# A change to a kernel

A Trainium2 kernel in Tile. Each change is traced through the code before it is run; then its result is given, and at the end why.

## The inputs

From the reference program:

~~~python
D_MODEL = 1024
BATCH = 1
SEQ = 1024
DEPTH = 1
DEC_BATCH = 1
DEC_SEQ = 32
PAST_LEN = 1024
CHUNK = 64
D_ATT = D_MODEL // 2
D_SSM = D_MODEL // 2
D_MIX = D_ATT + D_SSM
N_HEADS = D_ATT // 64
HEAD_DIM = 64
SSM_GROUP = 16
N_SSM_GROUPS = D_SSM // SSM_GROUP
STATE_DIM = 64
Q_BLOCK = 128
EPS = 1e-6
D_IN = 4 * D_ATT + 2 * D_SSM
kernel_name = 'hymba_s5_stickbreaking_stream_step'
~~~

The reference program's inputs, by name, type and shape:

~~~text
x_prompt: float32 [1, 1024, 1024]
x_sample: float32 [1, 32, 1024]
cache_k: float32 [1, 1, 1024, 8, 64]
cache_v: float32 [1, 1, 1024, 8, 64]
state_ssm_re: float32 [1, 1, 32, 64]
state_ssm_im: float32 [1, 1, 32, 64]
ln_g: float32 [1, 1024]
w_in: float32 [1, 1024, 3072]
ssm_a_re: float32 [1, 32, 64]
ssm_a_im: float32 [1, 32, 64]
ssm_log_dt: float32 [1, 32]
ssm_b_re: float32 [1, 32, 64, 16]
ssm_b_im: float32 [1, 32, 64, 16]
ssm_c_re: float32 [1, 32, 16, 64]
ssm_c_im: float32 [1, 32, 16, 64]
ssm_d: float32 [1, 512]
w_glu: float32 [1, 512, 512]
b_glu: float32 [1, 512]
g_att: float32 [1, 512]
g_ssm: float32 [1, 512]
w_out: float32 [1, 1024, 1024]
final_g: float32 [1024]
~~~

## The kernel

This version passes the check below. Parts that the changes do not touch are left out, as marked.

~~~python
import math
from contextlib import ExitStack
import concourse.bass as bass
import concourse.tile as tile
from concourse import mybir
from concourse._compat import with_exitstack
F32 = mybir.dt.float32
F32R = mybir.dt.float32r
BF = mybir.dt.bfloat16
I32 = mybir.dt.int32
AF = mybir.ActivationFunctionType
OP = mybir.AluOpType
D = 1024
TP = 1024
TS = 32
T = TP + TS
H = 8
KT = D // 128
EPS = 1e-6
TC = [(0, 256), (256, 384), (640, 416)]
NM = 416
NCH = 133
NB = 134
NK = 25
RSA = (1, 11, 13)
RSW = (14, 6, 6)
RSS = (9, 13, 17)
PST = 34
TMB = 1
WDVE = 1
PAY = 0
WAIT = {"W": 2, "U": 8, "b": 2, "S": 2, "glu": (14, 8, 8), "T": 2, "y": 14}
MAGIC = 12582912.0
TURN = 6.2831845
NEG = -1e30
CW = 1057
RATIO = (1.4, 1.4, 1.4, 1.4, 1.4, 1.4, 1.4, 1.4)
VIRT = 0.0
LAG = 2
DEC = [(2, 0, 3), (3, 0, 3)]
@with_exitstack
def hymba_step(ctx, tc, xT, xn, w_in, ln_g, kcT, vc, w_glu, b_glu, w_out, g_att, g_ssm, final_g,
               prm, h0, bmat, cvec, cbd, dsk, consts_in,
               y_out, kT_out, vT_out, st_out):
    nc = tc.nc
    const = ctx.enter_context(tc.tile_pool(name="const", bufs=1))
    big = ctx.enter_context(tc.tile_pool(name="big", bufs=1))
    wst = ctx.enter_context(tc.tile_pool(name="wst", bufs=2))
    dram = ctx.enter_context(tc.tile_pool(name="dram", bufs=1, space=bass.MemoryType.DRAM))
    psum = ctx.enter_context(tc.tile_pool(name="psum", bufs=1, space=bass.MemoryType.PSUM))
    ctx.enter_context(tc.manual_schedule())
    def pt(tag, n):
        return psum.tile([128, 512], F32, name=tag, tag=tag, bufs=n)
    def p_pj():
        return pt("pj", 2)
    def p_z():
        return pt("z", 2)
    def p_tr():
        return pt("tr", 2)
    def p_pv():
        return pt("pv", 2)
    def act(out, in_, f=AF.Copy, **kw):
        nc.scalar.activation(out, in_, f, **kw)
    def tt(out, a, b, op, eng=None):
        (eng or nc.vector).tensor_tensor(out, a, b, op)
    def ts(out, a, s1, s2, o1, o2=None, eng=None):
        if o2 is None:
            (eng or nc.vector).tensor_scalar(out, a, s1, None, o1)
        else:
            (eng or nc.vector).tensor_scalar(out, a, s1, s2, o1, o2)
    lng = const.tile([128, KT], F32, name="lng")
    nc.sync.dma_start(lng, ln_g)
    xh = big.tile([128, KT, T], F32R, name="xh")
    xl = big.tile([128, KT, T], F32R, name="xl")
    raw_t, hi_t, lo_t = {}, {}, {}
    NWC = 24
    def w_load(ci):
        r = wst.tile([128, KT // 2, 128], F32, name="w_raw")
        nc.scalar.dma_start(r, w_in[ci // 2][:, KT // 2 * (ci % 2):KT // 2 * (ci % 2 + 1)])
        raw_t[ci] = r
    def w_split(ci, eng=None):
        if ci % 2 == 0:
            hi_t[ci // 2] = wst.tile([128, KT, 128], F32R, name="w_hi")
            lo_t[ci // 2] = wst.tile([128, KT, 128], F32R, name="w_lo")
        c = slice(KT // 2 * (ci % 2), KT // 2 * (ci % 2 + 1))
        h, l = hi_t[ci // 2][:, c], lo_t[ci // 2][:, c]
        act(h, raw_t[ci])
        tt(l, raw_t.pop(ci), h, OP.subtract, eng or nc.gpsimd)
    U0, GS0, Q0 = 0, 4, 8
    V, QK, GA = (10, 11, 16, 20), (8, 13, 17, 21), (12, 15, 19, 23)
    ident = const.tile([128, 128], F32, name="ident")
    identb = const.tile([128, 128], BF, name="identb")
    maskb = const.tile([128, 160], BF, name="maskb")
    ones = const.tile([128, 1], F32, name="ones")
    nc.vector.memset(ones, 1.0)
    mhalf = const.tile([128, 1], F32, name="mhalf")
    nc.vector.memset(mhalf, -0.5)
    gatt = const.tile([128, 4], F32, name="gatt")
    gssm = const.tile([128, 4], F32, name="gssm")
    bglu = const.tile([128, 4], F32, name="bglu")
    rsA = const.tile([128, 9], F32, name="rsA")
    rsS = const.tile([128, 9], F32, name="rsS")
    Q = {}
    def open_pair0():
        p0 = ctx.enter_context(tc.tile_pool(name="p0", bufs=1))
        Q["A"] = p0.tile([128, TP], F32R, name="qA")
        Q["K"] = p0.tile([128, TP], F32R, name="kA")
        qB[0] = p0.tile([128, TP], F32R, name="qB0")
        kB[0] = p0.tile([128, TP], F32R, name="kB0")
        kL[0] = p0.tile([128, TP], F32R, name="kL0")
        vS[0] = p0.tile([128, 8, 256], F32R, name="vS0")
        for nm in ("BDh", "BDl"):
            Q[nm] = p0.tile([128, 4, 128], F32R, name=nm)
            nc.gpsimd.memset(Q[nm].bitcast(F32), 0.0)
        Q["KSh"] = p0.tile([128, 4, TS], F32R, name="KSh")
        Q["KSl"] = p0.tile([128, 4, TS], F32R, name="KSl")
        for nm in ("VSh", "VSl"):
            Q[nm] = p0.tile([TS, 4, 128], F32R, name=nm)
        Q["p"] = p0
        Q["sqA"] = p0.tile([128, T], F32, name="sqA")
    qB, kB, kL, vS = {}, {}, {}, {}
    kvst = ctx.enter_context(tc.tile_pool(name="kvst", bufs=2))
    ssm_d = dram.tile([128, 4, T], F32, name="ssm_d")
    att_d = dram.tile([128, 4, T], F32, name="att_d")
    tga_d = dram.tile([128, 4, TP], F32, name="tga_d")
    yp_d = dram.tile([T, D], F32, name="yp_d")
    def rsqrt(out, src, inv_n, t1, t2):
        g = nc.gpsimd
        ts(t1, src, inv_n, EPS, OP.mult, OP.add, g)
        tt(out, t1, mhalf[:t1.shape[0]].to_broadcast(list(t1.shape)), OP.pow, g)
        tt(t2, out, out, OP.mult, g)
        tt(t2, t2, t1, OP.mult, g)
        ts(t2, t2, -0.5, 1.5, OP.mult, OP.add, g)
        tt(out, out, t2, OP.mult, g)
    def sums(rs, sq):
        pp = p_tr()
        s_ = const.tile([128, 9], F32, name="sums")
        a_ = const.tile([128, 9], F32, name="sums1")
        b_ = const.tile([128, 9], F32, name="sums2")
        nc.vector.memset(s_, 1.0)
        for b in range(9):
            n = min(128, T - 128 * b)
            nc.tensor.matmul(pp[:n, b:b + 1], sq[:, 128 * b:128 * b + n], ones,
                             start=True, stop=True)
        nc.vector.tensor_copy(s_[:, 0:8], pp[:, 0:8])
        nc.vector.tensor_copy(s_[0:TS, 8:9], pp[0:TS, 8:9])
        rsqrt(rs, s_, 1.0 / 512, a_, b_)
    s2 = ExitStack()
    ss = s2.enter_context(tc.tile_pool(name="ss", bufs=1))
    pin = ss.tile([128, 3, 16], F32, name="pin")
    nc.sync.dma_start(pin, prm)
    xTr = xT.rearrange("(k p) t -> p k t", p=128)
    rsx = const.tile([128, T], F32, name="rsx")
    xin = tc.tile_pool(name="xin", bufs=1, side="right")
    xp = xin.__enter__()
    xr = {}
    def x_load(i):
        t0, n = TC[i]
        xr[i] = xp.tile([128, KT, n], F32, name=f"xr{i}")
        for k in range(0, KT, 4):
            nc.sync.dma_start(xr[i][:, k:k + 4], xTr[:, k:k + 4, t0:t0 + n])
    def x_split(i, k):
        t0, n = TC[i]
        c = xh[:, k, t0:t0 + n]
        act(c, xr[i][:, k], scale=lng[:, k:k + 1])
        nc.vector.scalar_tensor_tensor(xl[:, k, t0:t0 + n], xr[i][:, k], lng[:, k:k + 1], c,
                                       OP.mult, OP.subtract)
    def x_sq(i):
        act(xr[i], xr[i], AF.Square)
    rsc = const.tile([128, 9], F32, name="rsc")
    rst = const.tile([128, 2, 9], F32, name="rst")
    def x_rs(i):
        t0, n = TC[i]
        sq = xr[i]
        x_sq(i)
        yield RSA[i]
        for h in (4, 2, 1):
            tt(sq[:, 0:h], sq[:, 0:h], sq[:, h:2 * h], OP.add)
            yield 1
        nb = (n + 127) // 128
        b0 = t0 // 128
        yield RSW[i]
        ps = p_tr()
        for b in range(nb):
            m = min(128, n - 128 * b)
            nc.tensor.matmul(ps[:m, b:b + 1], sq[:, 0, 128 * b:128 * b + m], ones, start=True, stop=True)
            if m < 128:
                nc.vector.tensor_copy(rst[:m, 1, b0 + b:b0 + b + 1], ps[:m, b:b + 1])
                nb_ = b
            else:
                nb_ = b + 1
        nc.vector.tensor_copy(rst[:, 1, b0:b0 + nb_], ps[:, :nb_])
        c = slice(b0, b0 + nb)
        rsqrt(rsc[:, c], rst[:, 1, c], 1.0 / D, rst[:, 0, c], rst[:, 1, c])
        yield 6
        pb = p_tr()
        for b in range(nb):
            m = min(128, n - 128 * b)
            nc.tensor.matmul(pb[:, 128 * b:128 * b + m], rsc[:m, b0 + b:b0 + b + 1].to_broadcast([m, 128]),
                             ident[:m, :m], start=True, stop=True)
        act(rsx[:, t0:t0 + n], pb[:, :n])
        done.add(f"rs{i}")
    w0 = ss.tile([128, KT, 128], F32, name="w0", tag="U", bufs=2)
    for h in range(2):
# ... lines 205 to 207 left out
        if h == 0:
            xr[0] = xp.tile([128, KT, n], F32, name="xr0")
# ... lines 210 to 214 left out
    cst = ss.tile([128, 160], F32, name="cst", tag="V", bufs=2)
# ... lines 216 to 218 left out
    nc.sync.dma_start(bglu, b_glu)
    nc.vector.memset(rst[:, 1], 1.0)
    for h in range(2):
        raw_t[h] = w0[:, 4 * h:4 * h + 4]
# ... lines 223 to 230 left out
    def spawn(g):
        tasks.append([0, g])
    def tick():
        now[0] += 1
        for t in list(tasks):
            w = t[0]
            if (w not in done) if isinstance(w, str) else (w > now[0]):
                continue
            try:
                w = next(t[1])
            except StopIteration:
                tasks.remove(t)
                continue
            t[0] = w if isinstance(w, str) else now[0] + w
    def p_c():
        n_b[0] += 1
        return p_pv() if n_b[0] % 3 == 2 else p_pj()
    def after(f, m):
        if m >= 0:
            yield f"{f}{m}"
    n_b = [0]
    later = []
    def run_later():
        for f in list(later):
            f[0] -= 1
        while later and later[0][0] <= 0:
            later.pop(0)[1]()
    def proj(ci, evac, bank=p_pj):
        wh, wl = hi_t.pop(ci), lo_t.pop(ci)
        for i, (t0, n) in enumerate(TC):
            ps = bank()
            for k in range(KT):
# ... lines 263 to 265 left out
                if i < 2 and k == 4 and ci + 1 < NWC:
                    w_split(2 * ci + 2 + i, nc.vector if ci < WDVE else None)
                if k == 1 and i and 2 * ci + 2 + i < 2 * NWC:
                    w_load(2 * ci + 2 + i)
# ... lines 270 to 273 left out
    def scaled(i, t0, n, ps, st):
        o = st.tile([128, NM], F32, name="kv_out")
        tt(o[:, :n], ps[:, :n], rsx[:, t0:t0 + n], OP.mult)
        return o
    def flush():
        while later:
            run_later()
    def split_q(p, st):
        def evac(i, t0, n, ps):
# ... lines 283 to 287 left out
            act(qb[64:128, c], qo[64:128, :m])
            tt(qa[64:128, c], qo[0:64, :m], qa[0:64, c], OP.subtract)
            tt(qb[0:64, c], qo[64:128, :m], qb[64:128, c], OP.subtract)
            if m < n:
                for hh in range(2):
                    r = slice(64 * hh, 64 * hh + 64)
                    s = 32 * (2 * (p % 2) + hh)
                    act(Q["BDh"][r, p, s:s + 32], qo[r, m:n])
                    tt(Q["BDl"][r, p, s:s + 32], qo[r, m:n], Q["BDh"][r, p, s:s + 32], OP.subtract)
        return evac
    def split_k(p, st):
        def evac(i, t0, n, ps):
# ... lines 300 to 302 left out
            nc.sync.dma_start(kT_out[p * 128:(p + 1) * 128, t0:t0 + n], ko[:, :n])
            ka, kb, kl = Q["K"], kB[p % 2], kL[p % 2]
            act(ka[0:64, c], ko[0:64, :m])
            act(kb[64:128, c], ko[64:128, :m])
            tt(kl[0:64, c], ko[0:64, :m], ka[0:64, c], OP.subtract)
            tt(kl[64:128, c], ko[64:128, :m], kb[64:128, c], OP.subtract)
            act(ka[64:128, c], ko[0:64, :m])
            act(kb[0:64, c], ko[64:128, :m])
            if m < n:
                act(Q["KSh"][:, p], ko[:, m:n])
                tt(Q["KSl"][:, p], ko[:, m:n], Q["KSh"][:, p], OP.subtract)
        return evac
    def split_v(p, st):
        def evac(i, t0, n, ps):
            vo = scaled(i, t0, n, ps, st)
            nc.sync.dma_start(vT_out[p * 128:(p + 1) * 128, t0:t0 + n], vo[:, :n])
            def fin():
# ... lines 320 to 328 left out
                if m < n:
                    e = pp[0:TS, nb * 128:(nb + 1) * 128]
                    act(Q["VSh"][:, p], e)
                    tt(Q["VSl"][:, p], e, Q["VSh"][:, p], OP.subtract)
            later.append([5, fin])
        return evac
    def stack_v(dst, src):
        for hh in range(2):
            act(dst[:, :, 192 * hh:192 * hh + 64], src[:, :, 64 * hh:64 * hh + 64])
        for hh in range(2):
            tt(dst[:, :, 64 + 64 * hh:128 + 64 * hh], src[:, :, 64 * hh:64 * hh + 64],
               dst[:, :, 192 * hh:192 * hh + 64], OP.subtract)
    def drain(g):
        for _ in g:
            pass
    def wout_gen():
        for k in range(KT):
            for c in (slice(0, 512), slice(512, 1024)):
                r = wst.tile([128, 512], F32, name="w_raw")
                nc.scalar.dma_start(r, w_out[:, k, c])
                yield 900.0
                act(xh[:, k, c], r)
                tt(xl[:, k, c], r, xh[:, k, c], OP.subtract, nc.gpsimd)
                yield 900.0
    with ExitStack() as s1:
        Y1 = {}
        def open_y1():
            nc.vector.tensor_copy(identb, ident)
            nc.vector.tensor_copy(maskb, cst)
            xin.__exit__(None, None, None)
            y1 = s1.enter_context(tc.tile_pool(name="y1", bufs=1, side="right"))
            Y1["y"] = y1.tile([128, 4, T], F32, name="y_nat")
            Y1["g"] = y1.tile([128, 4, T], F32, name="tgs")
        h0t = ss.tile([128, 2, 16], F32, name="h0t")
        nc.sync.dma_start(h0t, h0)
        bm = ss.tile([128, 2, 16, 16], F32, name="bm", tag="Y")
        nc.sync.dma_start(bm, bmat)
        dst = ss.tile([128, 32], F32, name="dst")
        nc.sync.dma_start(dst, dsk)
        kidx = ss.tile([128, NK], F32, name="kidx")
        nc.sync.dma_start(kidx, consts_in[:, 288:288 + NK])
        P = ss.tile([128, 24, 16], F32, name="P")
        n_p = [0]
        def pv():
            n_p[0] += 1
            return P[:, n_p[0] - 1]
        gp = nc.gpsimd
        def stt(out, a, sc, b_, o1, o2):
            nc.vector.scalar_tensor_tensor(out, a, sc, b_, o1, o2)
        def exp_(out, x, t1, t2):
            ts(t1, x, 1.4426950408889634, MAGIC, OP.mult, OP.add, gp)
            yield PAY
            ts(t1, t1, MAGIC, -126.0, OP.subtract, OP.max, gp)
            yield PAY
            ts(t1, t1, 127.0, None, OP.min, None, gp)
# ... lines 384 to 400 left out
            ki = ss.tile([128, 16], I32, name="ki")
# ... lines 402 to 404 left out
        hpi = ss.tile([128, 1], F32, name="hpi")
        nc.vector.memset(hpi, math.pi / 2)
        def sincos(s_out, c_out, u, t1):
            act(s_out, u, AF.Sin, scale=TURN)
            stt(t1, u, -1.0, u, OP.mult, OP.min)
            act(c_out, t1, AF.Sin, scale=TURN, bias=hpi)
        def cms(ore, oim, ar, ai, br, bi, t, eng=None, conj=False):
            for o, a, b, c, d, f in ((ore, ar, br, ai, bi, conj), (oim, ar, bi, ai, br, not conj)):
                tt(o, a, b, OP.mult, eng)
                yield
                tt(t, c, d, OP.mult, eng)
                yield
                tt(o, o, t, OP.add if f else OP.subtract, eng)
                yield
        def cm(*a):
            for _ in cms(*a):
                pass
        PW = ss.tile([128, 2, 16, 9], F32, name="PW")
        bb = ss.tile([128, 2, 16, 16], F32, name="bb")
        fin = ss.tile([128, 4, 16], F32, name="fin")
        m8, ph, pl, p8 = pv(), pv(), pv(), pv()
        PWn = ss.tile([128, 16, 9], F32, name="PWn")
        are, aim, ldt = pin[:, 0], pin[:, 1], pin[:, 2]
        dt, mag, ang, fr, fi, w1, w2, w3, phi, den, x1, x2, sn, cs_, ar1 = [pv() for _ in range(15)]
        def params_a():
# ... lines 430 to 433 left out
            yield PAY
            ts(w1, w1, MAGIC, None, OP.subtract, None, gp)
            yield PAY
            c1 = 6.28125
# ... lines 438 to 458 left out
            yield PAY
            ts(w1, p8, MAGIC, MAGIC, OP.add, OP.subtract, gp)
            yield PAY
            tt(p8, p8, w1, OP.subtract, gp)
            yield PAY
            ts(ph, p8, MAGIC / 4096, MAGIC / 4096, OP.add, OP.subtract, gp)
            yield PAY
            tt(pl, p8, ph, OP.subtract, gp)
            yield PAY
            gp.memset(PW[:, 0, :, 0:1], 1.0)
            gp.memset(PW[:, 1, :, 0:1], 0.0)
            done.add("pa")
        def params_b():
            tt(x1, are, are, OP.mult)
            tt(x2, aim, aim, OP.mult)
            tt(den, x1, x2, OP.add)
            nc.vector.reciprocal(den, den)
            sincos(sn, cs_, phi, x1)
            tt(PW[:, 0, :, 1], mag, cs_, OP.mult)
            tt(PW[:, 1, :, 1], mag, sn, OP.mult)
        def params_c():
            t9 = ss.tile([128, 16, 8], F32, name="t9", tag="Ms")
            for s in (1, 2, 4):
                br = PW[:, 0, :, s:s + 1].to_broadcast([128, 16, s])
                bi = PW[:, 1, :, s:s + 1].to_broadcast([128, 16, s])
                cm(PW[:, 0, :, s + 1:2 * s + 1], PW[:, 1, :, s + 1:2 * s + 1],
                   PW[:, 0, :, 1:s + 1], PW[:, 1, :, 1:s + 1], br, bi, t9[:, :, :s], gp)
            ts(PWn, PW[:, 1], -1.0, None, OP.mult, None, gp)
        def params_d():
# ... lines 488 to 494 left out
            tt(x1, x1, x2, OP.add)
            tt(x2, sn, cs_, OP.subtract)
            tt(fr, x1, den, OP.mult)
            tt(fi, x2, den, OP.mult)
            tb = ss.tile([128, 16, 16], F32, name="tb", tag="tW")
# ... lines 500 to 504 left out
        M = {m: {} for m in range(4)}
        RT = ss.tile([128, 2, 16, NK], F32, name="RT")
        def angles():
            u = ss.tile([128, 16, NK], F32, name="ang_u", tag="bst")
            v = ss.tile([128, 16, NK], F32, name="ang_v", tag="W")
# ... lines 510 to 513 left out
            yield 1
            ts(v, v, MAGIC, MAGIC, OP.add, OP.subtract)
            yield 1
            tt(u, kb, ph[:, :, None].to_broadcast(sb), OP.mult)
            yield 1
            tt(u, u, v, OP.subtract)
            yield 1
            tt(v, kb, pl[:, :, None].to_broadcast(sb), OP.mult)
# ... lines 522 to 532 left out
        def s_tables(m):
# ... lines 534 to 537 left out
            cb = ss.tile([128, 2, 4, 32], F32, name="cb")
            nc.sync.dma_start(cb, cbd[:, :, g])
            cv = ss.tile([128, 2, 4, 16], F32, name="cv")
# ... lines 541 to 543 left out
            tv = ss.tile([128, 4, 8, 16], F32, name="tV")
            sh = [128, 4, 8, 16]
            yield "pd"
            W = ss.tile([128, 2, 4, 8, 16], F32, name="W")
            t = ss.tile([128, 4, 8, 16], F32, name="tW")
# ... lines 549 to 559 left out
            rot = z["rot"] = ss.tile([128, 2, 4, NB], F32, name="rot", bufs=2)
# ... lines 561 to 567 left out
            dec = z["dec"] = ss.tile([128, 4, NB], F32, name="dec", bufs=2)
# ... lines 569 to 573 left out
            V = z["V"] = ss.tile([128, 2, 4, 8, 16], F32, name="V", bufs=2)
# ... lines 575 to 581 left out
        def s_mats(m):
# ... lines 583 to 587 left out
            WT = ss.tile([128, 2, 4, 128], F32, name="WT")
# ... lines 589 to 602 left out
            Ms = ss.tile([128, 16, 8], F32, name="Ms")
            act(Ms, pm[:, :128].rearrange("p (g c) -> p c g", c=16))
            yield 1
            dd = ss.tile([128, 16, 8], F32, name="dd")
# ... lines 607 to 610 left out
            md = dram.tile([128, 128], F32, name="md", bufs=2)
# ... lines 612 to 615 left out
            Tm = ss.tile([128, 8, 128], F32, name="Tm", bufs=TMB)
# ... lines 617 to 622 left out
        def u_evac(m):
            uj = ss.tile([128, 8, NCH], F32, name="uj", bufs=2)
            nc.gpsimd.memset(uj[:, :, 128:129], 0.0)
            def evac(i, t0, n, ps):
                mm = min(n, TP - t0)
                for a, e, c in ((0, mm, t0 // 8), (mm, n, 129)):
                    if e > a:
                        tt(uj[:, :, c:c + (e - a) // 8], ps[:, a:e].rearrange("p (n j) -> p j n", j=8),
                           rsx[:, t0 + a:t0 + e].rearrange("p (n j) -> p j n", j=8), OP.mult)
                if i == 2:
                    ud = dram.tile([8, 128, NCH], F32, name="ud", bufs=4)
                    nc.sync.dma_start(ud.rearrange("j p n -> p j n"), uj)
                    UD[m] = ud
                    done.add(f"u{m}")
            return evac
        UD = {}
        def u_load(m):
            yield f"u{m}"
            yield from after("Y", m - 2)
            yield 2
            U = ss.tile([128, 8, NCH], F32, name="U", bufs=2)
            nc.sync.dma_start(U, UD[m].rearrange("j (c g) n -> (j c) g n", g=8))
            M[m]["U"] = U
            done.add(f"U{m}")
        def s_states(m):
# ... lines 648 to 654 left out
            b = ss.tile([128, 2, 4, NB], F32, name="bst")
# ... lines 656 to 665 left out
            E = ss.tile([128, 2, 4, NB], F32, name="E")
            t = ss.tile([128, 4, NB], F32, name="st_t")
            n1 = slice(1, NB)
            gp.memset(E[:, :, :, 0:1], 0.0)
            yield f"rot{m}"
            yield WAIT["b"]
            for _ in cms(E[:, 0, :, n1], E[:, 1, :, n1], rot[:, 0, :, n1], rot[:, 1, :, n1],
                         b[:, 0, :, n1], b[:, 1, :, n1], t[:, :, n1], None, True):
                yield 1
            nc.vector.tensor_copy(E[:, :, :, 129], h0t[:, :, 4 * m:4 * m + 4])
# ... lines 676 to 688 left out
        def s_out(m):
# ... lines 690 to 696 left out
            Y = ss.tile([128, 8, NCH], F32, name="Y")
# ... lines 698 to 713 left out
            yd = dram.tile([128, 8, NCH], F32, name="yd", bufs=2)
            nc.sync.dma_start(yd, Y)
            yj = ss.tile([128, 8, NCH], F32, name="yj", tag="uj", bufs=2)
# ... lines 717 to 722 left out
        def gs_evac(m):
            def evac(i, t0, n, ps):
                zo = scaled(i, t0, n, ps, kvst)
                tg = Y1["g"][:, m, t0:t0 + n]
                act(tg, zo[:, :n], AF.Sigmoid)
                tt(tg, tg, zo[:, :n], OP.mult)
            return evac
        ev = {}
        def at_step(slot, k, f, *a):
            ev.setdefault((slot, k), []).append((f, a))
        def slot(i, g):
            for k, _ in enumerate(g):
                tick()
                for f, a in ev.pop((i, k), []):
                    f(*a)
            assert not [e for e in ev if e[0] == i], ev
# ... lines 739 to 754 left out
        def open_glu():
# ... lines 756 to 759 left out
            gl = s1.enter_context(tc.tile_pool(name="gl", bufs=1, side="right"))
            G["p"] = gl
            Y1["sq"] = gl.tile([128, T], F32, name="sqS")
            G["h"] = gl.tile([128, 4, 512], F32R, name="wgh")
            G["l"] = gl.tile([128, 4, 512], F32R, name="wgl")
            ra = gl.tile([128, 3, 512], F32, name="wgra", tag="yh")
            rb = gl.tile([128, 1, 512], F32, name="wgrb", tag="yl")
# ... lines 767 to 769 left out
            for k in range(4):
                r = ra[:, k] if k < 3 else rb[:, 0]
                act(G["h"][:, k], r)
                tt(G["l"][:, k], r, G["h"][:, k], OP.subtract)
                yield 1
            done.add("G")
        def lag(f):
            def g(i, *a):
                yield f"rs{i}"
                f(i, *a)
            return lambda *a: spawn(g(*a))
        G = {}
        YH = {}
        def glu_y(i):
            t0, n = TC[i]
            gl = G["p"]
            yh = gl.tile([128, 4, NM], F32R, name="yh")
            yl = gl.tile([128, 4, NM], F32R, name="yl")
            act(yh[:, :, :n], Y1["y"][:, :, t0:t0 + n])
            tt(yl[:, :, :n], Y1["y"][:, :, t0:t0 + n], yh[:, :, :n], OP.subtract)
            YH[i] = yh, yl
        def glu(i):
            yield "G" if i == 0 else f"glu{i - 1}"
            glu_y(i)
            yield WAIT["glu"][i]
            t0, n = TC[i]
            yh, yl = YH[i]
            for m in range(4):
# ... lines 798 to 802 left out
                sg = G["p"].tile([128, NM], F32, name="sg", bufs=2)
# ... lines 804 to 807 left out
                if m == 0:
                    act(sq, yv, AF.Square)
                else:
                    act(sg[:, :n], yv, AF.Square)
                    tt(sq, sq, sg[:, :n], OP.add, nc.gpsimd)
                yield 2
            done.add(f"glu{i}")
        def ssm_gate():
            yield "glu2"
            for m in range(4):
                yv = Y1["y"][:, m]
                nc.vector.scalar_tensor_tensor(yv, yv, gssm[:, m:m + 1], Y1["g"][:, m], OP.mult, OP.mult)
                nc.sync.dma_start(ssm_d[:, m], yv)
                yield 2
            sums(rsS, Y1["sq"])
        at_step(6, 0, spawn, open_glu())
        for i in range(3):
            at_step(6, 0, spawn, glu(i))
        at_step(6, 0, spawn, ssm_gate())
        def until(f):
            while f not in done:
                assert tasks
                tick()
        b0 = iter((p_z, p_z, p_pv))
        slot(0, proj(U0, lag(u_evac(0)), lambda: next(b0)()))
        for m in range(1, 4):
            slot(m, proj(U0 + m, lag(u_evac(m)) if m == 1 else u_evac(m), p_c))
        for m in range(4):
            slot(4 + m, proj(GS0 + m, gs_evac(m), p_c))
# ... lines 837 to 839 left out
        slot(10, proj(V[0], split_v(0, kvst)))
        while tasks:
            tick()
        flush()
    s3 = ctx.enter_context(ExitStack())
    at = s3.enter_context(tc.tile_pool(name="at", bufs=1))
    qB[1] = at.tile([128, TP], F32R, name="qB1")
    kB[1] = at.tile([128, TP], F32R, name="kB1")
    kL[1] = at.tile([128, TP], F32R, name="kL1")
    vS[1] = at.tile([128, 8, 256], F32R, name="vS1")
    NC_ = 2
    cbuf = [at.tile([128, CW], F32, name=f"cb{i}") for i in range(NC_)]
    for c in cbuf:
        nc.vector.memset(c[:, CW - 1:CW], 1.0)
    n_c = [0]
    attT = {}
    flags = set()
    ratio = [1.0]
    attS = at.tile([128, 4, TS], F32, name="attS")
    tgaS = at.tile([128, 4, TS], F32, name="tgaS")
    tga = {}
    SC = 1.0 / 8.0
    def z_tile(mms, width, dst, mask):
        ps = p_z()
        for i, (a, b, nn) in enumerate(mms):
            nc.tensor.matmul(ps[:, :nn], a, b, start=(i == 0), stop=(i == len(mms) - 1 and mask is None))
        if mask is not None:
            nc.tensor.matmul(ps[:, width - mask.shape[1]:width], identb, mask, start=False, stop=True)
        act(dst[0], ps[:, :width], AF.Sigmoid, scale=-SC)
        act(dst[1], ps[:, :width], AF.Sigmoid, scale=SC)
    def beta(n):
        if n <= 512:
            return at.tile([128, 512], F32, name="betaS", bufs=2)
        return at.tile([128, CW - 1], F32, name="betaL", bufs=4)
    def c_tile():
        n_c[0] += 1
        return cbuf[n_c[0] % NC_]
    def s1_unit(p, h, j, out):
        q = Q["A"] if h == 0 else qB[p % 2]
        k = Q["K"] if h == 0 else kB[p % 2]
        r = slice(64 * h, 64 * h + 64)
        nm = 256 * (j + 1)
        fin = None
        for t in (2 * j, 2 * j + 1):
            n = 128 * (t + 1)
            c, be = c_tile(), beta(n if t % 2 else n + 128)
            out.append(be)
            o = CW - 1 - n
            qs = slice(128 * t, 128 * t + 128)
            for s0 in range(0, nm, 512):
                e = min(s0 + 512, nm)
                w = min(e, n) - s0
                mms = [(q[:, qs], k[:, s0:e], e - s0), (q[r, qs], kL[p % 2][r, s0:e], e - s0)]
                z_tile(mms, w, (c[:, o + s0:o + s0 + w], be[:, s0:s0 + w]),
                       maskb[:, 0:128] if s0 + w == n else None)
                if fin is not None:
                    s1_fin(*fin)
                    fin = None
                yield 2 * (e - s0 + 6) / 2.4 + 55
            fin = c, be, n
        s1_fin(*fin)
    def s1_fin(c, be, n):
        o = CW - 1 - n
        cc = c[:, o:CW - 1]
        nc.vector.tensor_tensor_scan(cc[:, ::-1], cc[:, ::-1], cc[:, ::-1], 1.0, OP.mult, OP.bypass)
        tt(be[:, :n], be[:, :n], c[:, o + 1:CW], OP.mult)
    pvq = []
    n_w = [0]
    def pop_pv():
        _, c, f = pvq.pop(0)
        f()
        return c
    def push_pv(ids, cost, f):
        pvq.append((min(ids), cost, f))
        c = 0.0
        while len(pvq) > LAG:
            c += pop_pv()
        return c
    def w_tiles():
        n_w[0] += 1
        while any(i <= n_w[0] - 3 for i, _, _ in pvq):
            pop_pv()
        return (at.tile([128, 512], F32R, name="wth", bufs=3), at.tile([128, 512], F32R, name="wtl", bufs=3))
    def wt_split(pp, c0, n, nk=128):
        wh, wl = w_tiles()
        if c0:
            for w in (wh, wl):
                nc.gpsimd.memset(w[:, 0:c0].bitcast(F32), 0.0)
        act(wh[:nk, c0:n], pp[:nk, c0:n])
        tt(wl[:nk, c0:n], pp[:nk, c0:n], wh[:nk, c0:n], OP.subtract)
        return wh, wl
    def s3_unit(p, h, j, ba, bb_):
        nblk = 2 * (j + 1)
        vs = vS[p % 2]
        st = {"n": 0}
        if h == 1:
            tg = at.tile([128, 256], F32, name="tg", bufs=2)
            nc.sync.dma_start(tg, tga_d[:, p, 256 * j:256 * j + 256])
        def pv_mm(blocks, wh, wl):
            def f():
                if st["n"] == 0:
                    st["ps"] = p_pv()
                for kb, c0 in blocks:
                    for w in (wh, wl):
                        nc.tensor.matmul(st["ps"][:, 0:256], vs[:, kb, 128 * h:128 * h + 128], w[:, c0:c0 + 256],
                                         start=(st["n"] == 0), stop=(st["n"] == 2 * nblk - 1))
                        st["n"] += 1
                if st["n"] == 2 * nblk:
                    end()
            return f
        def end():
            if h == 0:
                attT[p, j] = at.tile([128, 256], F32, name="attT", bufs=5)
            a = attT[p, j]
            main = slice(64 * h, 64 * h + 64)
            oth = slice(64 - 64 * h, 128 - 64 * h)
            ps = st["ps"]
            act(a[main], ps[oth, 0:256])
            tt(a[main], ps[main, 0:256], a[main], OP.add)
            if h == 1:
                c = slice(256 * j, 256 * j + 256)
                add_sq(p, c, a)
                nc.vector.scalar_tensor_tensor(a, a, gatt[:, p:p + 1], tg, OP.mult, OP.mult)
                nc.sync.dma_start(att_d[:, p, c], a)
                if j == 1:
                    flags.add(f"att{p}")
        for kp in range(j + 1):
            last = kp == j
            k0, k1 = 2 * kp, 2 * kp + 1
            if last:
                lay = [(bb_, k1, 128), (ba, k0, 256), (bb_, k0, 384)]
                blocks = [(k1, 0), (k0, 256)]
            else:
                lay = [(ba, k0, 0), (bb_, k0, 128), (ba, k1, 256), (bb_, k1, 384)]
                blocks = [(k0, 0), (k1, 256)]
            pp = p_tr()
            for b, kb, c0 in lay:
                nc.tensor.transpose(pp[:, c0:c0 + 128], b[:, 128 * kb:128 * kb + 128], ident)
            wh, wl = wt_split(pp, 128 if last else 0, 512)
            yield 121 * len(lay)
            yield push_pv([n_w[0]], 4 * 262 / 2.4, pv_mm(blocks, wh, wl))
    def chain(*gs):
        for g in gs:
            r = yield from g
        return r
    kraw = {}
    def k_load(qd, i):
        p = 2 * qd + i % 2
        kraw[i] = at.tile([128, 512], F32, name="kc_raw")
        nc.sync.dma_start(kraw[i], kcT[p * 128:(p + 1) * 128, 512 * (i // 2):512 * (i // 2) + 512])
    def v_load(qd, i):
        kraw[i] = at.tile([128, 2, 256], F32, name="kc_raw")
        nc.sync.dma_start(kraw[i], vc[256 * i:256 * i + 256, 256 * qd:256 * qd + 256]
                          .rearrange("(b k) c -> k b c", k=128))
    def decode_s1(qd, out):
        c, be = c_tile(), beta(CW - 1)
        out.append(be)
        for i in range(4):
            p = 2 * qd + i % 2
            kh, kl = w_tiles()
            kr = kraw.pop(i)
            act(kh, kr)
            tt(kl, kr, kh, OP.subtract)
            if i < 3:
                k_load(qd, i + 1)
            else:
                v_load(qd, 0)
            yield 400.0
            if i % 2 == 0:
                ps = p_z()
            bh, bl = Q["BDh"][:, p], Q["BDl"][:, p]
            for n, (a, b) in enumerate(((bh, kh), (bl, kh), (bh, kl))):
                nc.tensor.matmul(ps, a, b, start=(i % 2 == 0 and n == 0), stop=(i % 2 == 1 and n == 2))
            if i % 2:
                sg = slice(512 * (i // 2), 512 * (i // 2) + 512)
                act(c[:, sg], ps, AF.Sigmoid, scale=-SC)
                act(be[:, sg], ps, AF.Sigmoid, scale=SC)
            yield 3 * 216.0
        mms = []
        for p in (2 * qd, 2 * qd + 1):
            bh, bl, kh, kl = Q["BDh"][:, p], Q["BDl"][:, p], Q["KSh"][:, p], Q["KSl"][:, p]
            mms += [(bh, kh, 32), (bl, kh, 32), (bh, kl, 32)]
        z_tile(mms, 32, (c[:, 1024:1056], be[:, 1024:1056]), maskb[:, 128:160])
        yield 7 * 55.0
        s1_fin(c, be, CW - 1)
    def decode_s3(qd, be):
        st = {"n": 0}
        def mm(blocks, wh, wl, vh, vl, nk, last=False):
            def f():
                if st["n"] == 0:
                    st["ps"] = p_pv()
                for i, b in enumerate(blocks):
                    ws = slice(128 * b, 128 * b + 128)
                    for n, (w, v) in enumerate(((wh, vh), (wl, vh), (wh, vl))):
                        nc.tensor.matmul(st["ps"][:, 0:256], w[0:nk, ws], v[0:nk, 256 * i:256 * i + 256],
                                         start=(st["n"] == 0), stop=(last and n == 2))
                        st["n"] += 1
                if last:
                    R = kvst.tile([128, NM], F32, name="kv_out")
                    for i in range(4):
                        r = slice(32 * i, 32 * i + 32)
                        act(R[r, 0:64], st["ps"][r, 64 * i:64 * i + 64])
                    st["R"] = R
            return f
        def end():
            pp = p_tr()
            nc.tensor.transpose(pp[0:64, 0:128], st["R"][:, 0:64], ident)
            pr = pp[0:64, 0:128].rearrange("p (a h q) -> p h a q", h=2, q=32)
            for h in range(2):
                act(attS[64 * h:64 * h + 64, 2 * qd:2 * qd + 2], pr[:, h])
            for p in (2 * qd, 2 * qd + 1):
                a = attS[:, p]
                add_sq(p, slice(TP, T), a)
                nc.vector.scalar_tensor_tensor(a, a, gatt[:, p:p + 1], tgaS[:, p], OP.mult, OP.mult)
                nc.sync.dma_start(att_d[:, p, TP:T], a)
            flags.add(f"dec{qd}")
        for g in range(3):
            nb = 4 if g < 2 else 1
            nk = 128 if g < 2 else TS
            pp = p_tr()
            for b in range(nb):
                k0 = 512 * g + 128 * b
                nc.tensor.transpose(pp[0:nk, b * 128:b * 128 + 128], be[:, k0:k0 + nk], ident)
            wh, wl = wt_split(pp, 0, 128 * nb, nk=nk)
            idw = n_w[0]
            yield 121.0 * nb
            if g == 2:
                q2 = slice(2 * qd, 2 * qd + 2)
                yield push_pv([idw], 3 * 110.0, mm([0], wh, wl, Q["VSh"][:, q2].rearrange("p a c -> p (a c)"),
                                                   Q["VSl"][:, q2].rearrange("p a c -> p (a c)"), TS, True))
                break
            for i in (2 * g, 2 * g + 1):
                vh, vl = w_tiles()
                vr = kraw.pop(i).rearrange("p b c -> p (b c)")
                act(vh, vr)
                tt(vl, vr, vh, OP.subtract)
                if i < 3:
                    v_load(qd, i + 1)
                yield 400.0
                yield push_pv([idw, n_w[0]], 6 * 110.0, mm([2 * (i % 2), 2 * (i % 2) + 1], wh, wl, vh, vl, 128))
        yield push_pv([1 << 30], 150.0, end)
    def pipeline():
        units = []
        for p in range(4):
            for h in range(2):
                for j in (3, 0, 2, 1):
                    units.append((p, h, j))
                    if (p, h, j) in DEC:
                        units.append(("dec", DEC.index((p, h, j))))
        live = []
        def tail(u, out):
            if u[0] == "dec":
                yield from decode_s3(u[1], out[0])
            else:
                yield from s3_unit(*u, *out)
        for i, u in enumerate(units + [None, None]):
            out = []
            if u is None:
                first = iter(())
                n1 = 0
            elif u[0] == "dec":
                first = decode_s1(u[1], out)
                n1 = 9
            else:
                p, h, j = u
                if (h, j) == (0, 3):
                    yield f"qkv{p}"
                ratio[0] = RATIO[2 * p + h]
                first = s1_unit(p, h, j, out)
                n1 = 2 * (1 + j // 2)
            second, n3 = iter(()), 0
            if len(live) == 2 or u is None:
                v = live.pop(0)
                second = tail(*v)
                n3 = 13 if v[0][0] == "dec" else 2 * v[0][2] + 2
            if units[i + 1:i + 2] and units[i + 1] and units[i + 1][0] == "dec":
                k_load(units[i + 1][1], 0)
            a = b = 0
            e1 = e3 = False
            yield VIRT
            while not (e1 and e3):
                if not e1 and (e3 or a * n3 <= b * n1):
                    a += 1
                    x = next(first, None)
                    e1 = x is None
                else:
                    b += 1
                    x = next(second, None)
                    e3 = x is None
                if x is not None:
                    yield x
            if u is not None:
                live.append((u, out))
                if u[0] != "dec" and u[1:] == (0, 1):
                    flags.add(f"A{u[0]}")
        while pvq:
            yield pop_pv()
    def add_sq(p, c, a):
        s = Q["sqA"]
        if p == 0:
            tt(s[:, c], a, a, OP.mult, nc.gpsimd)
        else:
            t = kvst.tile([128, NM], F32, name="kv_out")
            n = c.stop - c.start
            tt(t[:, :n], a, a, OP.mult, nc.gpsimd)
            tt(s[:, c], s[:, c], t[:, :n], OP.add, nc.gpsimd)
    def ga_evac(p, st):
        def evac(i, t0, n, ps):
            m = min(n, TP - t0)
            zo = scaled(i, t0, n, ps, st)
            sg = st.tile([128, NM], F32, name="kv_out")
            act(sg[:, :n], zo[:, :n], AF.Sigmoid)
            tt(sg[:, :n], sg[:, :n], zo[:, :n], OP.mult)
            nc.sync.dma_start(tga_d[:, p, t0:t0 + m], sg[:, :m])
            if m < n:
                nc.vector.tensor_copy(tgaS[:, p], sg[:, m:n])
        return evac
    def flag(f):
        flags.add(f)
        yield 0.0
    def need(f):
        yield f
    def weave(main, fill):
# ... lines 1163 to 1178 left out
        for c in main:
            if isinstance(c, str):
                while c not in flags:
                    assert step() is not None, c
                have = 0.0
                continue
            have = min(have + c * ratio[0], 4000.0)
            while have > 0 and not wait[1]:
                d = step()
                if d is None:
                    break
                have -= d
        while not wait[1]:
            assert step() is not None or wait[1]
    def wout_gen(k):
        for c in (slice(0, 512), slice(512, 1024)):
            r = wst.tile([128, 512], F32, name="w_raw")
            nc.scalar.dma_start(r, w_out[:, k, c])
            yield 0.0
            act(xh[:, k, c], r)
            tt(xl[:, k, c], r, xh[:, k, c], OP.subtract, nc.gpsimd if c.start else None)
            yield 0.0
    def blk(b):
        return min(128, T - 128 * b), slice(128 * b, min(T, 128 * b + 128))
    B = {}
    def open_out():
        p0 = Q["p"]
        B["O"] = p0.tile([128, 2, 4, 128], F32, name="O", tag="kL0")
        B["S"] = p0.tile([128, 2, 2, 4, 128], F32R, name="S", tag="vS0")
        B["x"] = [p0.tile([128, D], F32, name=f"x{i}", tag=t) for i, t in enumerate(("qB0", "kB0"))]
        yield 0.0
    def out_load(d, yd, b):
        n, tsl = blk(b)
        nc.sync.dma_start(B["O"][:, b % 2, :, :n], d[:, :, tsl])
        nc.sync.dma_start(B["x"][b % len(B["x"])][:n], yd[tsl])
    def out_split(b):
        n, _ = blk(b)
        o, S = B["O"][:, b % 2, :, :n], B["S"][:, b % 2]
        act(S[:, 0, :, :n], o)
        tt(S[:, 1, :, :n], o, S[:, 0, :, :n], OP.subtract)
    def out_half(br, rs, b, bank):
        n, _ = blk(b)
        S, x = B["S"][:, b % 2], B["x"][b % len(B["x"])]
        for hf in range(2):
            cs = slice(512 * hf, 512 * hf + 512)
            ps = bank()
            for k in range(4):
                for f, (s_, w) in enumerate(((0, xh), (1, xh), (0, xl))):
                    nc.tensor.matmul(ps[:n], S[:, s_, k, :n], w[:, 4 * br + k, cs],
                                     start=(k == 0 and f == 0), stop=(k == 3 and f == 2))
                yield 3 * 518 / 2.4
            nc.vector.scalar_tensor_tensor(x[:n, cs], ps[:n], rs[:n, b:b + 1], x[:n, cs], OP.mult, OP.add)
# ... lines 1231 to 1254 left out
    weave(pipeline(), chain(*fills))
    sums(rsA, Q["sqA"])
    s3.close()
    with ExitStack() as s4:
        ou = s4.enter_context(tc.tile_pool(name="ou", bufs=1))
        gf = ou.tile([128, D], F32, name="gf")
        nc.sync.dma_start(gf, bass.AP(tensor=final_g.tensor, offset=final_g.offset, ap=[[0, 128], [1, D]]))
        B["x"] = B["x"] + [ou.tile([128, D], F32, name=f"x{i}") for i in (2, 3)]
        B["O"] = ou.tile([128, 2, 4, 128], F32, name="O")
# ... lines 1264 to 1267 left out
        def bank():
            n_o[0] += 1
            return p_z() if n_o[0] % 2 else p_pj()
        for b in range(9):
            n, tsl = blk(b)
# ... lines 1273 to 1278 left out
            s2_ = ou.tile([128, 4], F32, name="s2_", bufs=2)
            sq = ou.tile([128, D], F32, name="sqy", bufs=2)
# ... lines 1281 to 1284 left out
def _layout(i):
    import numpy as np
    f = np.float32
    A = {k: np.asarray(v) for k, v in i.items()}
# ... lines 1289 to 1295 left out
    for p in range(1, 4):
        order += [c(v, 1), c(ga, 0)] if p == 1 else [c(ga, p - 1), c(v, p)]
        order += [c(q, p), c(k, p)]
    order += [c(ga, 3)]
# ... lines 1300 to 1331 left out
_OUTS = [("y_out", (T, D)), ("kT_out", (512, T)), ("vT_out", (512, T)), ("st_out", (128, 4, 16))]
def kernel(**inputs):
# ... lines 1334 to 1338 left out
    for name, a in _layout(inputs).items():
        a = np.ascontiguousarray(a)
        arrays[f"in_{name}"] = a
        args.append(nc.dram_tensor(f"in_{name}", a.shape, mybir.dt.from_np(a.dtype), kind="ExternalInput").ap())
    for name, shape in _OUTS:
        args.append(nc.dram_tensor(name, shape, F32, kind="ExternalOutput").ap())
# ... lines 1345 to 1355 left out
~~~

## The check

Each version is built for the chip and then run in the instruction-level simulator with its race detector on. The run must end, and the outputs must be finite and agree with the reference within bounds. A version can fail by a data race, a semaphore race, a deadlock, NaN or inf, wrong values, a read of memory that it has not written, or a refusal by the build. The simulator fills memory that was never written with NaN and refuses most reads of bytes that still belong to an earlier tile. Tile gives a tile its slot at its first write; tiles of one tag take their slots in the order in which the code first writes them, while other ready work may be reordered; a deadlock over slots is found when the kernel is built.

## Change 1, to the kernel above

~~~diff
--- before.py
+++ after.py
@@ -37,6 +37,7 @@
 RATIO = (1.4, 1.4, 1.4, 1.4, 1.4, 1.4, 1.4, 1.4)
 VIRT = 0.0
 LAG = 2
+DY = 1500.0
 DEC = [(2, 0, 3), (3, 0, 3)]
 @with_exitstack
 def hymba_step(ctx, tc, xT, xn, w_in, ln_g, kcT, vc, w_glu, b_glu, w_out, g_att, g_ssm, final_g,
@@ -134,9 +135,7 @@
         tt(out, out, t2, OP.mult, g)
     def sums(rs, sq):
         pp = p_tr()
-        s_ = const.tile([128, 9], F32, name="sums")
-        a_ = const.tile([128, 9], F32, name="sums1")
-        b_ = const.tile([128, 9], F32, name="sums2")
+        s_, a_, b_ = rsc, rst[:, 0], rst[:, 1]
         nc.vector.memset(s_, 1.0)
         for b in range(9):
             n = min(128, T - 128 * b)
@@ -904,6 +903,7 @@
         nc.vector.tensor_tensor_scan(cc[:, ::-1], cc[:, ::-1], cc[:, ::-1], 1.0, OP.mult, OP.bypass)
         tt(be[:, :n], be[:, :n], c[:, o + 1:CW], OP.mult)
     pvq = []
+    n_g = [0, 0]
     n_w = [0]
     def pop_pv():
         _, c, f = pvq.pop(0)
@@ -933,6 +933,9 @@
         vs = vS[p % 2]
         st = {"n": 0}
         if h == 1:
+            n_g[0] += 1
+            while n_g[1] < n_g[0] - 2:
+                pop_pv()
             tg = at.tile([128, 256], F32, name="tg", bufs=2)
             nc.sync.dma_start(tg, tga_d[:, p, 256 * j:256 * j + 256])
         def pv_mm(blocks, wh, wl):
@@ -949,7 +952,7 @@
             return f
         def end():
             if h == 0:
-                attT[p, j] = at.tile([128, 256], F32, name="attT", bufs=5)
+                attT[p, j] = at.tile([128, 256], F32, name="attT", bufs=4)
             a = attT[p, j]
             main = slice(64 * h, 64 * h + 64)
             oth = slice(64 - 64 * h, 128 - 64 * h)
@@ -961,6 +964,7 @@
                 add_sq(p, c, a)
                 nc.vector.scalar_tensor_tensor(a, a, gatt[:, p:p + 1], tg, OP.mult, OP.mult)
                 nc.sync.dma_start(att_d[:, p, c], a)
+                n_g[1] += 1
                 if j == 1:
                     flags.add(f"att{p}")
         for kp in range(j + 1):
@@ -985,28 +989,34 @@
     kraw = {}
     def k_load(qd, i):
         p = 2 * qd + i % 2
-        kraw[i] = at.tile([128, 512], F32, name="kc_raw")
+        kraw[i] = at.tile([128, 512], F32, name="kc_raw", bufs=2)
         nc.sync.dma_start(kraw[i], kcT[p * 128:(p + 1) * 128, 512 * (i // 2):512 * (i // 2) + 512])
     def v_load(qd, i):
-        kraw[i] = at.tile([128, 2, 256], F32, name="kc_raw")
+        kraw[i] = at.tile([128, 2, 256], F32, name="kc_raw", bufs=2)
         nc.sync.dma_start(kraw[i], vc[256 * i:256 * i + 256, 256 * qd:256 * qd + 256]
                           .rearrange("(b k) c -> k b c", k=128))
     def decode_s1(qd, out):
         c, be = c_tile(), beta(CW - 1)
         out.append(be)
+        sp = {}
+        def split(i):
+            sp[i] = w_tiles()
+            kr = kraw.pop(i)
+            act(sp[i][0], kr)
+            tt(sp[i][1], kr, sp[i][0], OP.subtract)
+            if i < 2:
+                k_load(qd, i + 2)
+            else:
+                v_load(qd, i - 2)
+        split(0)
+        yield 400.0
         for i in range(4):
             p = 2 * qd + i % 2
-            kh, kl = w_tiles()
-            kr = kraw.pop(i)
-            act(kh, kr)
-            tt(kl, kr, kh, OP.subtract)
             if i < 3:
-                k_load(qd, i + 1)
-            else:
-                v_load(qd, 0)
-            yield 400.0
+                split(i + 1)
             if i % 2 == 0:
                 ps = p_z()
+            kh, kl = sp.pop(i)
             bh, bl = Q["BDh"][:, p], Q["BDl"][:, p]
             for n, (a, b) in enumerate(((bh, kh), (bl, kh), (bh, kl))):
                 nc.tensor.matmul(ps, a, b, start=(i % 2 == 0 and n == 0), stop=(i % 2 == 1 and n == 2))
@@ -1014,7 +1024,7 @@
                 sg = slice(512 * (i // 2), 512 * (i // 2) + 512)
                 act(c[:, sg], ps, AF.Sigmoid, scale=-SC)
                 act(be[:, sg], ps, AF.Sigmoid, scale=SC)
-            yield 3 * 216.0
+            yield DY
         mms = []
         for p in (2 * qd, 2 * qd + 1):
             bh, bl, kh, kl = Q["BDh"][:, p], Q["BDl"][:, p], Q["KSh"][:, p], Q["KSl"][:, p]
@@ -1073,9 +1083,9 @@
                 vr = kraw.pop(i).rearrange("p b c -> p (b c)")
                 act(vh, vr)
                 tt(vl, vr, vh, OP.subtract)
-                if i < 3:
-                    v_load(qd, i + 1)
-                yield 400.0
+                if i < 2:
+                    v_load(qd, i + 2)
+                yield DY / 2
                 yield push_pv([idw, n_w[0]], 6 * 110.0, mm([2 * (i % 2), 2 * (i % 2) + 1], wh, wl, vh, vl, 128))
         yield push_pv([1 << 30], 150.0, end)
     def pipeline():
@@ -1099,7 +1109,7 @@
                 n1 = 0
             elif u[0] == "dec":
                 first = decode_s1(u[1], out)
-                n1 = 9
+                n1 = 6
             else:
                 p, h, j = u
                 if (h, j) == (0, 3):
@@ -1114,6 +1124,7 @@
                 n3 = 13 if v[0][0] == "dec" else 2 * v[0][2] + 2
             if units[i + 1:i + 2] and units[i + 1] and units[i + 1][0] == "dec":
                 k_load(units[i + 1][1], 0)
+                k_load(units[i + 1][1], 1)
             a = b = 0
             e1 = e3 = False
             yield VIRT
~~~

### Trace

1. The diff in order:
 - `DY = 1500.0`: a cost constant.
 - `sums`: three const tiles are replaced by `rsc`, `rst[:, 0]`, `rst[:, 1]`.
 - `n_g = [0, 0]`: count of h=1 units started and ended. A `while` pops `pvq` before a `tg` tile (2 slots).
 - `attT`: 5 slots to 4.
 - `kc_raw`: 1 slot to 2, for both `k_load` and `v_load`.
 - `decode_s1`: the split of block i+1 is written before the matmuls of block i (`wth`/`wtl`, 3 slots). Loads run two ahead, and the yields change.
 - `decode_s3`: `v_load(i + 2)` for i < 2, with yield `DY / 2`.
 - `pipeline`: `n1` 9 to 6, and `k_load` of 0 and 1.

2. `sums`. `rsc` is [128, 9], `rst` is [128, 2, 9], so all three views are [128, 9], as the old tiles were. `nc.vector.memset(s_, 1.0)` fills all of `rsc` before `rsqrt` reads it; the copies then replace columns 0:8 and rows 0:32 of column 8. In `rsqrt`, t1 (`a_`) is written whole from `src`, and t2 (`b_`) is written by `tt(t2, out, out, ...)` before it is read. Does anyone still need the old `rsc`? Its printed readers are the broadcast matmuls in `x_rs`, which are traced before `done.add(f"rs{i}")`. The first `sums` follows "glu2", which follows the `u` projections that use `rsx`. The result goes to `rsS` or `rsA`, which are separate tiles, so the second call destroys nothing the first left. Tile tracks the reuse on these tiles.

3. `tg` counter. Order per h=1 pass is j = 3, 0, 2, 1, with 4, 1, 3, 2 pushes. After j=3, `pvq` holds kp2 and kp3. After j=0 it holds kp3 and j0. At j=2, `n_g` = [3, 0]: 0 < 1, so one pop runs kp3, which reaches `end()` and makes `n_g[1]` 1. At j=1, `n_g[0]` = 4 and the condition asks for 2 ends; the pushes of j=2 have already popped j0. Can `pop_pv` meet an empty list? `pipeline` exhausts each tail before the next begins, so all earlier units are fully pushed, and draining gives `n_g[1]` = `n_g[0]` - 1, above the bound. The loop ends.

4. `attT` with 4 slots. The h=0 ends of pair p write j=3, 0, 2, 1: four tiles. The fifth is (p+1, 0, 3). Its slot is that of (p, 3), last accessed by the end of (p, 1, 3): `add_sq`, the multiply and the `att_d` DMA. `pvq` is first in, first out, so that end is emitted before the end of (p+1, 0, 3). Four live tiles suffice.

5. `kc_raw`, two slots. `pipeline` loads k0 and k1. `split(0)` pops k0, reads it, then loads k2. `split(1)` pops k1, loads k3. `split(2)` pops k2 and calls `v_load(qd, 0)`, setting key 0, which is free. `split(3)` pops k3 and sets key 1. `decode_s3`: i=0 pops v0, loads v2; i=1 pops v1, loads v3; i=2 and i=3 pop without loading. Each new tile follows both readers of the tile two before. The next decode's k0 and k1 come a pair later, after all v tiles have been read. No missing key arises.

6. `wth`/`wtl` in `decode_s1`. Question: can the tail take slots while a split still waits for its matmul? When dec starts, `live` is [(p-1, 1, 1), (p, 0, 3)], so the tail is a j=1 unit: n3=4, two `w_tiles` calls. With n1=6 the rule `a * n3 <= b * n1` gives this sequence, numbers relative to N:
 - a=1: split(0) takes N+1.
 - b=1: kp0 takes N+2.
 - a=2: split(1) takes N+3, matmul 0 reads N+1.
 - b=2: kp0 is pushed with id N+2.
 - a=3: split(2) takes N+4 (slot of N+1, already read), matmul 1 reads N+3.
 - a=4: split(3) takes N+5. `i <= n_w[0] - 3` catches N+2 and pops kp0 if it is still queued. Matmul 2 reads N+4.
 - b=3: kp1 takes N+6. a=5: matmul 3 reads N+5.
 - b=4: kp1 is pushed. a=6: `z_tile` for the new keys.
 No slot is retaken before its reader is emitted. Dec 1 has the same neighbours, (2, 1, 1), and the same sequence. Within `decode_s3` the ids per g are idw, idw+1, idw+2, as before.

7. `decode_s1` PSUM. `ps = p_z()` is taken at i=0 and i=2 only. The start flag sits on the first matmul of each pair and no second z tile is opened inside the group by this generator or its tail. `yield` counts: 1 + 4 + 1 = 6, matching `n1 = 6`.

8. Space, near the limit, so in bytes per partition at the attention phase, padded to 32.
 - const, after: 32+512+256+320+32+32+96+128+4224+64+96 = 5792 (5984 before).
 - big: 67584. wst: 4096+8192+8192 = 20480. kvst: 3328.
 - p0: 20480+8192+4096+1024+4096+4224 = 42112.
 - at: 12288+8192+8512+1024+4096+16896+2048+4096+12288+4096 = 73536 (72512 before).
 Total 212832, against 224 KiB less 16 KiB of descriptor scratch, the about 208 KiB that the Trainium skill gives in its SBUF size table. It fits, narrowly. Without the 192 bytes freed in `sums` it would be 213024, above the limit. Lines are left out, so an unseen const tile could disturb this, but the printed sum stays under.

9. The yields. `weave` adds `c * ratio[0]` to the budget, capped at 4000, so `DY` only lets more fill work in. Could that cause a slot cycle on `kv_out` (2 slots)? `R` is written in the last decode matmul closure and read by the later `end`. After dec, the push of (p, 0, 0) pops that closure, and the first push of the following tail pops `end`. Fill in between may take `kv_out` tiles; two of them live at the same time would wait on R. The costs in that window are unchanged, only its phase against the fill moves. Most of `weave` and the fill list are left out, so no cycle can be shown.

10. Orders of data between fill and main rest on flags such as `A{p}`, `qkv{p}` and `att{p}`, still added at the same places. Costs do not gate correctness there.

11. Weighing. Every changed slot count closes by hand, and the space total fits narrowly. The riskiest new access is the early split into `wth`/`wtl` across a yield, closed by `while any(i <= n_w[0] - 3 ...)` together with the interleave of step 6. What remains is the shifted phase around `R` and the tight space. The forecast is a pass.

Verdict before the run: it passes the check (chance of passing: 80 in 100).

### Result

The version passed the check.

## Why change 1 passed

A near version deadlocked:

~~~text
DeadlockException: Deadlock detected!
Tile tg_6378 (needed by I-6379, InstDMACopy from kernel.py::936) is waiting for a slot of tag 'tg' (without tag= or offset=, a tile's tag is its name) of pool 'at' (bufs=2); all of that tag's slots are held by tg_6209, tg_6342.
Tile pv_6455 (needed by I-6456, InstMatmult from kernel.py::943) is waiting for a slot of tag 'pv' (without tag= or offset=, a tile's tag is its name) of pool 'psum' (bufs=2); all of that tag's slots are held by pv_6294, pv_6425.
If the tiles on a line above must be live at the same time, raise bufs= for their tag or give some of them another tag.
  line 1351, in kernel: with tile.TileContext(nc) as tc:
~~~

From that version to this one:

~~~diff
--- before.py
+++ after.py
@@ -904,4 +904,5 @@
         tt(be[:, :n], be[:, :n], c[:, o + 1:CW], OP.mult)
     pvq = []
+    n_g = [0, 0]
     n_w = [0]
     def pop_pv():
@@ -933,4 +934,7 @@
         st = {"n": 0}
         if h == 1:
+            n_g[0] += 1
+            while n_g[1] < n_g[0] - 2:
+                pop_pv()
             tg = at.tile([128, 256], F32, name="tg", bufs=2)
             nc.sync.dma_start(tg, tga_d[:, p, 256 * j:256 * j + 256])
@@ -961,4 +965,5 @@
                 nc.vector.scalar_tensor_tensor(a, a, gatt[:, p:p + 1], tg, OP.mult, OP.mult)
                 nc.sync.dma_start(att_d[:, p, c], a)
+                n_g[1] += 1
                 if j == 1:
                     flags.add(f"att{p}")
~~~

The place most easily broken is `tg`, which has two slots. An h=1 unit writes its `tg` at the start, but the reader is in `end()`, which waits in `pvq` because of `LAG = 2`. After j=3, `pvq` holds kp2 and kp3. The j=0 push pops kp2. Without the counter, the third unit, j=2, emits its `tg` DMA before kp3 has run `end()` of j=3. With it, `n_g` is [3, 0], one pop runs `end()`, and the reader precedes the DMA.

In the near version `tg_6378` waits while `tg_6209` and `tg_6342` hold the slots. The numbers fit j=2, j=3 and j=0 (likely). `pv_6455` waits as well.

The first passing kernel has the same late reader and no counter, so the order alone does not deadlock. A cycle also needs the reader to depend on something behind that DMA. Likely an ACT or VectorE operation of the fill awaits a `nc.sync` load queued behind it and stands ahead of `end()`. The message does not print that link. The first kernel's different interleave likely avoided it (not run separately). The message states that a tile waits while other tiles hold all slots of its tag; that a slot is held until its last reader is how Tile releases a tile.

On a chip. No chip run of this version is shown, and a pass in the simulator leaves that open.

The trace in hindsight. The forecast was right. Step 3 decided it: the recount gives `n_g` = [3, 0] at j=2, one pop, and `end()` of j=3 before the new DMA. It asked whether `pop_pv` could empty the list, and did not say what happens without the loop. Step 11 named the `wth`/`wtl` split as riskiest, while the near run points to `tg`. Step 6 is false in part. `push_pv([n_w[0]], ...)` is evaluated after the yield that follows `wt_split`, and by then `split(1)` has raised `n_w[0]`, so kp0 is pushed with id N+3, although its tiles are N+2. At a=4 the test `i <= n_w[0] - 3` compares with N+2 and does not pop kp0, which is still queued. `split(3)` therefore writes its tiles before kp0's matmuls are emitted; they are emitted at b=3. The pass shows only that this late reader closed no cycle here. Recounted and right: the order of the a and b turns in step 6, four `attT` slots, and the total of 212832 bytes. Steps 8 and 9 rest partly on left-out lines; the pass settles that the build found room and that no slot cycle arose around `R` in this schedule.

To carry over. When a tile is written at once but its last reader sits in a deferred queue, count how many such tiles are open before that reader is emitted. If that exceeds `bufs`, check what is queued behind the blocked DMA, since a change of interleave alone can close the cycle.
